# A change to a kernel

A Trainium2 kernel in raw Bass. Each change is traced through the code before it is run; then its result is given, and at the end why.

## The inputs

From the reference program:

~~~python
D_MODEL = 2048
BATCH = 1
SEQ = 256
DEPTH = 1
CONV_CH = 1024
CONV_K = 31
N_HEADS = 8
QK_NOPE = 128
QK_ROPE = 64
V_HEAD = 128
QK_HEAD = QK_NOPE + QK_ROPE
Q_LORA = 768
KV_LORA = 512
ATTN_CH = N_HEADS * V_HEAD
MIX_WIDTH = CONV_CH + ATTN_CH
IN_COLS = 2 * CONV_CH + Q_LORA + KV_LORA + QK_ROPE
ROPE_THETA = 10000.0
Q_BLOCK = 128
D_FF = ((8 * D_MODEL // 3 + 255) // 256) * 256
EPS = 1e-6
POOL_WIDTH = D_MODEL // 2
POOL_WINDOWS = (2, 4, 8, 16)
POOL_GROUP = POOL_WIDTH // len(POOL_WINDOWS)
LRU_WIDTH = D_MODEL // 2
LRU_HEADS = 8
LRU_HEAD_DIM = LRU_WIDTH // LRU_HEADS
CONV_WIDTH = 4
LRU_C = 8.0
MIX_WIDTH_2 = POOL_WIDTH + LRU_WIDTH
IN_PROJ_WIDTH = POOL_WIDTH + 2 * LRU_WIDTH
PEER_HEADS = 8
PEER_N_KEYS = 128
PEER_N_EXPERTS = PEER_N_KEYS * PEER_N_KEYS
PEER_D_KEY = 256
PEER_HALF = PEER_D_KEY // 2
PEER_TOPK = 16
PEER_CHUNK = 128
_drawn_inputs = setup_inputs
def setup_inputs(seed=0):
    out = dict(first_inputs(seed))
    for name, value in second_inputs(seed + 1).items():
        if name != "x":
            out[name + "_2"] = value
    return out
def setup_inputs(seed=0):
    import zlib
    import numpy as np
    out = dict(_drawn_inputs(seed))
    spreads = {}
    factors = {'conv_ln_b': 3.154,
     'norm1_g_2': 3.928,
     'pool_b_2': 7.617,
     'pool_scale_2': 18.987,
     'conv_b_2': 12.506,
     'gate_a_b_2': 64.0,
     'gate_x_b_2': 50.406,
     'norm2_g_2': 30.272,
     'norm_f_g_2': 7.851}
    for name, (base, spread) in spreads.items():
        noise = np.random.default_rng([zlib.crc32(name.encode()), seed]).standard_normal(out[name].shape)
        drawn = base * np.exp(spread * noise) if base else spread * noise
        out[name] = __import__('jax').numpy.asarray(drawn.astype(out[name].dtype))
    for name, factor in factors.items():
        out[name] = (out[name] * factor).astype(out[name].dtype)
    return out
~~~

## The kernel

This version passes the check below. Parts that the changes do not touch are left out, as marked.

~~~python
from contextlib import ExitStack
import numpy as np
import concourse.bass as bass
from concourse import mybir
ALU = mybir.AluOpType
ACT = mybir.ActivationFunctionType
AX = mybir.AxisListType
F32 = mybir.dt.float32
F32R = mybir.dt.float32r
I32 = mybir.dt.int32
U32 = mybir.dt.uint32
P = 128
S = 256
TT = S // P
D = 2048
DT = D // P
# ... lines 17 to 21 left out
QK = NOPE + ROPE
QLT = 768 // P
# ... lines 24 to 31 left out
WMAX = max(POOL_WINDOWS)
LRU_C = 8.0
LCONV = 4
PH = 8
NKEY = 128
TOPK = 16
HSLOTS = TT * TOPK
# ... lines 39 to 81 stand in the diff
HCH = 16
CHUNKS = [(c, min(HCH, FT - c)) for c in range(0, FT, HCH)]
def unit_plan():
    seq = [("in1", 26, True), ("kraw", 1, False), ("ukv", HEADS // 2, False), ("uq", HEADS, False), ("out1", 16, True)]
    for j, (_, n) in enumerate(CHUNKS):
# ... lines 87 to 93 left out
        for _ in range(n):
# ... lines 95 to 102 left out
UNIT0, PIECE0, PLAIN0, FREE, LOADS = unit_plan()
NORMS = (("x", 16), ("kv", KVT), ("q", QLT), ("ln", CT), ("conv", CT), ("attn", 8), ("post", 16),
         ("ffn", 16), ("postf", 16), ("n1", 16), ("n2", 16))
NI = {name: n for n, (name, _) in enumerate(NORMS)}
# ... lines 107 to 119 left out
def param_columns():
    at, col = {}, 0
    for tile in PARAM_TILES:
        for name, rows in tile:
# ... lines 124 to 126 left out
def build(nc, A, out):
    PC, NPARAM = param_columns()
    with ExitStack() as ctx:
        def sem(name):
            return ctx.enter_context(nc.semaphore(name))
        base = -(-nc.sbuf_base // 64) * 64
        place = {}
        at = base
# ... lines 135 to 138 left out
        def sb(name, region, start, shape, dt=F32):
            return nc.alloc_sbuf_tensor_at(name, shape, dt, offset=place[region] + 4 * start)
        raw = sb("raw", "raw", 0, [P, RING, UNIT])
# ... lines 142 to 144 left out
        xhi, xlo = x_split[:, :, 0, :], x_split[:, :, 1, :]
        res = sb("res", "res", 0, [P, DT, S])
        tmp = sb("tmp", "tmp", 0, [P, DT, S])
        mix = sb("mix", "mix", 0, [P, DT, S])
        r_at = [0]
        def keep(name, shape, dt=F32):
            n = int(np.prod(shape[1:]))
            t = sb(name, "rest", r_at[0], shape, dt)
            r_at[0] += -(-n // 8) * 8
            assert r_at[0] <= 4736
            return t
# ... lines 156 to 175 stand in the diff
        conv_u = sb("conv_u", "arena", 2048, [P, CT, CPAD + S])
        q_lat = sb("q_lat", "arena", 4336, [P, QLT, S])
        kv_lat = sb("kv_lat", "arena", 5872, [P, KVT, S])
        k_raw = sb("k_raw", "arena", 6896, [P, S])
        sig = sb("sig", "arena", 7152, [P, 2, 2, S])
        sq_ln = sb("sq_ln", "arena", 2048, [P, CT, S])
# ... lines 182 to 195 left out
        LPAD = LCONV - 1
# ... lines 197 to 205 left out
        l_m = tmp[:, 8:16, :]
        l_r = mix[:, 8:16, :]
        acc = sb("acc", "arena", 0, [P, TT, D])
        keysT = sb("keysT", "tmp", 0, [P, 2 * PH, NKEY])
        gain_d = sb("gain_d", "arena", TT * D + 2 * PH * NKEY, [P, D])
        W0 = UNIT0["out2"] + 16
# ... lines 212 to 219 stand in the diff
        wq = [sb(f"wq{m}", region, start, [P, KU, 2, P]) for m, (region, start) in enumerate(wq_homes)]
        qh = sq_r
        sc = [sb(f"sc{t}", "xhi", t * 2 * PH * NKEY, [P, PH, 2, NKEY]) for t in range(TT)]
        work = sb("work", "spare", 0, [P, 2, NKEY])
        cand = sb("cand", "spare", 256, [P, TOPK * TOPK])
        cand2 = sb("cand2", "spare", 512, [P, TOPK * TOPK])
# ... lines 226 to 231 left out
        cposf = sb("cposf", "spare", 928, [P, 2, TOPK])
        pl_all = ctx.enter_context(nc.psum_tensor("pl", [P, 2048], F32))
        pg_all = ctx.enter_context(nc.psum_tensor("pg", [P, 2048], F32))
        pl = [pl_all[:, n * 512:(n + 1) * 512] for n in range(4)]
        pg = [pg_all[:, n * 512:(n + 1) * 512] for n in range(4)]
# ... lines 237 to 247 left out
        slot_full = [sem(f"slot_full{n}") for n in range(RING)]
# ... lines 249 to 330 left out
        wq_in += [s for s in [sem(f"wq_in{n}") for n in range(1, PH)] for _ in range(2)]
# ... lines 332 to 337 left out
        sel_max = sem("sel_max")
        sel_exp = sem("sel_exp")
        sel_ready = sem("sel_ready")
# ... lines 341 to 352 stand in the diff
        weight_ready = sem("weight_ready")
        z_ready = sem("z_ready")
        fin_sq = sem("fin_sq")
        fin_inv = sem("fin_inv")
        fin_rstd = sem("fin_rstd")
        fin_out = sem("fin_out")
        stored = sem("stored")
        dve_step = sem("dve_step")
# ... lines 361 to 366 stand in the diff
            return sum(k for m, k in NORMS[:n] if m not in LATE)
        def two_tiles(a, g, i=None):
            return a[:, 2 * g:2 * g + 2, :] if i is None else a[:, bass.ds(i * 4 + 2 * g, 2), :]
# ... lines 370 to 380 left out
        def in2_unit(g):
            name, first = ("in2a", 0) if g < 8 else ("in2b", 8) if g < 11 else ("in2c", 11)
# ... lines 383 to 385 left out
        def _(sp):
            for c in range(4):
                sp.dma_start(res[:, 4 * c:4 * c + 4, :], A["x"][:, 4 * c:4 * c + 4, :]).then_inc(x_in[c], 16)
            sp.dma_start(par[:], A["par"]).then_inc(par_in, 16)
            def slot_free(unit, i=None, step=0):
                if unit < RING:
                    return
                split, count = FREE[unit - RING]
                s = w_lo if split else plain_used
                if i is None:
                    sp.wait_ge(s, count)
                else:
                    sp.wait_ge(s, i * step + (count - step))
            def split_unit(unit, src, k=KU):
                dst = raw[:, unit % RING, 0:k * CG].rearrange("p (k c) -> p k c", k=k)
                sp.dma_start(dst, src).then_inc(slot_full[unit % RING], 16)
# ... lines 402 to 407 left out
            def groups(unit, n, parts, halves_first=False):
# ... lines 409 to 413 left out
                with sp.Fori(1, n) as i:
                    for j, (w, cols, step, k0, k) in enumerate(parts):
                        for half in range(2):
                            u = unit + 2 * j + half
                            slot_free(u + RING, i, 8)
                            src = w[0, (k0 + half * k) * P:(k0 + (half + 1) * k) * P, bass.ds(i * step + cols, CG)]
# ... lines 420 to 425 left out
            for n in range(HEADS // 2):
# ... lines 427 to 429 left out
                sp.dma_start(plain(u, KVT, c), block_of(A["w_ukv"], 0, KVT, n * c, c)).then_inc(slot_full[u % RING], 16)
            for m in range(HEADS):
# ... lines 432 to 434 left out
                for a in range(2):
                    for at, c, m in ((a * NOPE, 0, NOPE), (2 * NOPE + a * ROPE, NOPE, ROPE)):
                        src = block_of(A["w_uq"], half * QLT // 2, QLT // 2, (2 * n + a) * QK + c, m)
                        sp.dma_start(w[:, :, at:at + m], src).then_inc(slot_full[u % RING], 16)
# ... lines 439 to 448 left out
            for n, w in enumerate(("gate_a_w_2", "gate_x_w_2")):
                u = UNIT0["gates"] + n
                slot_free(u)
                sp.dma_start(plain(u, 8, P), A[w][0].rearrange("h p c -> p h c")).then_inc(slot_full[u % RING], 16)
            for n in range(8, 12):
                if n == 11:
                    u = UNIT0["pool"]
                    slot_free(u)
                    sp.dma_start(plain(u, 4, 2, 2 * P), A["pool_w_2"][0].rearrange("g (k p) c -> p g k c", p=P))\
                        .then_inc(slot_full[u % RING], 16)
                group(in2_unit(n), A["w_in_2"], IN2_COLS[n])
            groups(UNIT0["out2"], 4, [(A["w_out_2"], j * CG, 2 * CG, 0, KU) for j in range(2)])
            sp.wait_ge(lru_y, 8)
            sp.dma_start(gain_d[:], A["norm2_g_2"].broadcast_to([P, D])).then_inc(zgain_in, 16)
            sp.wait_ge(pool_done, 4)
            sp.dma_start(keysT[:], A["peer_keys_2"]).then_inc(keys_in, 16)
            for m in range(15):
                if 3 <= m < 7:
                    slot_free(W0 + m - 3)
                elif m == 7:
                    sp.wait_ge(piece_used, PIECE0["out2"] + 32)
# ... lines 470 to 477 stand in the diff
                    sp.dma_start(out[0, t * P:(t + 1) * P, q * 512:(q + 1) * 512], acc[:, t, q * 512:(q + 1) * 512])\
                        .then_inc(stored, 16)
            sp.wait_ge(stored, 4 * 16 * TT)
        @block.gpsimd
        def _(pool):
            steps = [0]
            def link(ins):
                steps[0] += 1
                ins.then_inc(const_step, 1)
                pool.wait_ge(const_step, steps[0])
            nc.gpsimd.memset(ones[:], 1.0).then_inc(const_ready, 1)
# ... lines 489 to 491 left out
            HR = ROPE // 2
            link(nc.gpsimd.memset(rotT[:], 0.0))
            for c in range(0, P, HR):
                second = c // HR % 2
                cols = rotT[:, c:c + HR]
                last = nc.gpsimd.affine_select(out=cols, in_=cols, compare_op=ALU.not_equal, fill=1.0 if second else -1.0,
                                               base=HR - c if second else -HR - c, pattern=[[-1, HR]], channel_multiplier=1)
            last.then_inc(const_ready, 1)
            for i in range(HR):
                f = float(np.float32(ROPE_THETA) ** np.float32(-2.0 * i / ROPE))
                last = nc.gpsimd.memset(freq_row[0:1, :].rearrange("p (a b) -> p a b", b=HR)[:, :, i:i + 1], f)
            last.then_inc(const_ready, 1)
            link(nc.gpsimd.memset(mask[:], 0.0))
            link(nc.gpsimd.affine_select(out=mask[:, 0, :], in_=mask[:, 0, :], compare_op=ALU.is_ge, fill=MASKED,
                                         base=0, pattern=[[-1, P]], channel_multiplier=1))
# ... lines 507 to 514 stand in the diff
                n = sq_count(NI[name], -1)
                if m:
                    pool.wait_ge(norm_sum, NI[ADDED[m - 1]] + 1)
# ... lines 518 to 521 left out
                with pool.Fori(1, 3) as i:
                    for j in range(2):
                        pool.wait_ge(norm_sq, i * 2 + (n + j + 1))
                        pool.sem_inc(pool_step, 1)
# ... lines 526 to 528 left out
                        pool.sem_inc(pool_step, 1)
# ... lines 530 to 532 left out
            for j, (table, t, n, k) in enumerate(ROW_ORDER):
                b, _, _, before = ROW_PLAN[j]
                if j == 0:
                    pool.wait_ge(sel_first, 1)
                elif (table == "u" and k == 0) or j == 8:
                    pool.wait_ge(sel_ready, t * PH + n + 1)
                if j == 0:
                    pool.wait_ge(tok_r, 8)
                if j in ROWS_FREE:
                    pool.wait_ge(wq_used, ROWS_FREE[j])
                if before:
# ... lines 544 to 551 stand in the diff
            mm = nc.tensor.matmul
            def norm_total(n, sq, t0=0, t1=None):
                tiles = NORMS[n][1]
# ... lines 555 to 562 left out
            def wide_total(name):
# ... lines 564 to 571 left out
                mm(pnorm, ones[:], last[:, 1, :], start=False, stop=True).then_inc(norm_sum, 1)
# ... lines 573 to 609 left out
            def two_groups(piece, arriving, name, apart=True):
                for x in range(KU):
                    if x % 2 == 0:
                        pe.wait_ge(x_lo, SPLITS[arriving] + x // 2 + 1)
                    for q in range(4):
# ... lines 615 to 618 left out
                        if apart:
                            last = mm(pl[q], w, x_split[:, x].rearrange("p h s -> p (h s)"), start=(x == 0), stop=False,
                                      skip_group_check=True)
# ... lines 622 to 627 left out
                for q in range(4):
                    n = piece + q
                    pe.wait_ge(w_lo, n + 1)
                    for x in range(KU):
                        last = mm(pl[q][:, 0:S], wlo[:, n % 4, x, :], x_split[:, x, 0, :], start=False, stop=False,
                                  skip_group_check=True)
# ... lines 634 to 851 left out
            def queries(n, halves=(0, 1), tokens=range(TT), done=wq_used):
                bank, cols, width = pl[n % 2], tokens[0] * P, len(tokens) * P
                for half in halves:
# ... lines 855 to 858 left out
                    for t in range(KU):
                        for f in range(2):
                            first = half == 0 and t == 0 and f == 0 and tokens[0] == 0
# ... lines 862 to 879 left out
            def token_rows(t):
                pe.wait_ge(norm_inv, NI["n2"] + 1)
                for m in range(4 * t, 4 * t + 4):
# ... lines 883 to 889 left out
                    bank = pg[f4] if t == 0 else pl[3 - m % 2]
# ... lines 891 to 912 left out
                    peer_scores(n - 1)
            peer_scores(PH - 1)
            def add_row(t, n, k):
# ... lines 916 to 951 stand in the diff
            def copy(o, i):
                return nc.scalar.activation(o, i, ACT.Copy)
            def four(bank):
                return bank[:].rearrange("p (a b) -> p a b", a=4)
            def two(bank):
                return bank[:].rearrange("p (a b) -> p a b", a=2)
            def norm_squares(n, src, sq):
                tiles = NORMS[n][1]
                for t in range(0, tiles, 4):
                    e = min(t + 4, tiles)
                    activation(sq[:, t:e, :], src[:, t:e, :], ACT.Square).then_inc(norm_sq, 1)
            def norm_root(n):
# ... lines 964 to 966 left out
                activation(rstd[:], invms[:], ACT.Sqrt).then_inc(norm_rstd, 1)
            def weights_hi(unit, piece, k=KU, i=None, step=0, halves=(0, 1), after=None, parts=(0, 1)):
                for half in halves:
                    u = unit + half
                    act.wait_ge(slot_full[u % RING], landed(u) if i is None else i * (2 * step) + landed(u))
                    w = raw[:, u % RING, 0:k * CG].rearrange("p (k f c) -> p k f c", k=k, f=2)
                    for f in parts:
# ... lines 974 to 978 left out
                        copy(whi[:, n % 4, 0:k, :], w[:, :, f, :]).then_inc(w_hi, 1)
            def input_hi(ready, gain, unit, piece, after):
                def square(t):
                    activation(tmp[:, t:t + 2, :], res[:, t:t + 2, :], ACT.Square).then_inc(norm_sq, 1)
                for t in range(0, DT, 2):
# ... lines 984 to 987 left out
                    activation(xhi[:, t + 1, :], res[:, t + 1, :], ACT.Copy, scale=col(gain, t + 1)).then_inc(x_hi, 1)
# ... lines 989 to 1008 left out
            def in1_out(g):
                act.wait_ge(piece_used, PIECE0["in1"] + 4 * (g + 1))
                a, b = PAIRS[g % 2]
                if g < 8:
                    j = g // 2
                    if g % 2 == 0:
                        dst, fn = conv_a[:, 2 * j:2 * j + 2, :], ACT.Copy
                    else:
                        dst, fn = sig[:, j % 2], ACT.Sigmoid
                        if j >= 2:
                            act.wait_ge(u_ready, j - 1)
                else:
                    j = g - 8
                    dst, fn = (kv_lat[:, 2 * j:2 * j + 2, :] if j < 2 else q_lat[:, 2 * j - 4:2 * j - 2, :]), ACT.Copy
# ... lines 1023 to 1283 left out
            def score_copy(n, tokens=range(TT)):
                act.wait_ge(sc_done, 1 if n == 0 and tokens[0] == 0 else n + 2)
                bank = four(pl[2 + n % 2])
                for t in tokens:
                    copy(sc[t][:, n], bank[:, 2 * t:2 * t + 2]).then_inc(sc_ready, 1)
            def gate_exp(t, n):
                act.wait_ge(sel_max, t * PH + n + 1)
                at = t * HROWS + n * TOPK
                g = gate[:, at:at + TOPK]
                activation(g, g, ACT.Exp, scale=small[:, 56 + t:57 + t]).then_inc(sel_exp, 1)
            def gelu_dots(pair):
                act.wait_ge(dot_done, (pair + 1) * 2 * TOPK)
                d = dots[:, pair * 2 * TOPK:(pair + 1) * 2 * TOPK]
                activation(d, d, ACT.Gelu_apprx_tanh).then_inc(act_ready, 1)
            def weight_matrix(t, n, k):
                at = ROW_PLAN[ROW_AT["v", t, n, k]][2]
                if k <= 1:
                    act.wait_ge(weight_ready, t * PH // 2 + n // 2 + 1)
                if at > 4:
                    act.wait_ge(row_added, at - 4)
                c = t * HROWS + n * TOPK + k
                activation(diag[:, (at - 1) % 4, :], ident[:], ACT.Copy, scale=dots[:, c:c + 1]).then_inc(diag_ready, 1)
            def final_root(t):
                act.wait_ge(fin_inv, t + 1)
                activation(small[:, 36 + t:37 + t], small[:, 34 + t:35 + t], ACT.Sqrt).then_inc(fin_rstd, 1)
# ... lines 1309 to 1311 left out
            copy(small[:, 56:56 + TT], pl[3][:, 0:TT * P].rearrange("p (t c) -> p t c", t=TT)[:, :, 0]).then_inc(rstd_tok, 1)
            for m in range(8):
                act.wait_ge(tok_T, m + 1)
                t, f4 = m // 4, m % 4
                copy(acc[:, t, f4 * 512:(f4 + 1) * 512], pg[f4] if t == 0 else pl[3 - m % 2]).then_inc(tok_r, 1)
# ... lines 1317 to 1321 left out
            for n in range(3, PH):
# ... lines 1323 to 1326 left out
                if n == 5:
                    gate_exp(0, 0)
                    gate_exp(0, 1)
# ... lines 1330 to 1357 stand in the diff
            V = nc.vector
            steps = [0]
            def link(ins):
                steps[0] += 1
                ins.then_inc(dve_step, 1)
                dve.wait_ge(dve_step, steps[0])
# ... lines 1364 to 1794 left out
            def wide(ap, axis, shape):
                return ap.unsqueeze(axis).broadcast_to(shape)
# ... lines 1797 to 1817 left out
            def choose(t, n):
# ... lines 1819 to 1821 left out
                link(V.tensor_scalar(cposi[:, 1, :], ci, 15, None, ALU.bitwise_and))
                at = t * HROWS + n * TOPK
                V.tensor_tensor(gate[:, at:at + TOPK], ctop[:], ctop[:, 0:1].broadcast_to([P, TOPK]), ALU.subtract)\
# ... lines 1825 to 1831 stand in the diff
                link(last)
                for half in range(2):
# ... lines 1834 to 1843 stand in the diff
                at = t * HROWS + n * TOPK + k
                dve.wait_ge(row_full[b], 16 * use)
                V.tensor_tensor_reduce(row[b][:], row[b][:], z_tok[:], 1.0, 0.0, ALU.mult, ALU.add, dots[:, at:at + 1])\
                    .then_inc(dot_done, 1)
            def sum_row(n, k):
                b, use, count, _ = ROW_PLAN[ROW_AT["v", 1, n, k]]
                at = HROWS + n * TOPK + k
# ... lines 1851 to 1858 stand in the diff
                g3 = gate[:, first:first + 2 * TOPK].rearrange("p (s k) -> p s k", k=TOPK)
                dve.wait_ge(sel_exp, 2 * pair + 2)
                link(V.tensor_reduce(s2, g3, AX.X, ALU.add))
                link(V.reciprocal(s2, s2))
                link(V.tensor_tensor(g3, g3, wide(s2, 2, [P, 2, TOPK]), ALU.mult))
                dve.wait_ge(act_ready, pair + 1)
                w = slice(first, first + 2 * TOPK)
                V.tensor_tensor(dots[:, w], gate[:, w], dots[:, w], ALU.mult).then_inc(weight_ready, 1)
            def final_scale(t):
                link(V.tensor_scalar(small[:, 34 + t:35 + t], small[:, 32 + t:33 + t], 1.0 / D, EPS, ALU.mult, ALU.add))
                V.reciprocal(small[:, 34 + t:35 + t], small[:, 34 + t:35 + t]).then_inc(fin_inv, 1)
            def final_rows(t):
                dve.wait_ge(gain_ready, 1)
# ... lines 1872 to 1878 stand in the diff
                ci = cpos[:, m].bitcast(I32)
                V.tensor_scalar(cposi[:, 0, m], ci, 4, None, ALU.logical_shift_right)
                link(V.tensor_scalar(cposi[:, 1, m], ci, 15, None, ALU.bitwise_and))
                link(V.tensor_copy(cposf[:, :, m], cposi[:, :, m]))
# ... lines 1883 to 1897 stand in the diff
            link(V.match_replace(cand2[:], ctop[:, 0:8], cand[:], NEG))
            experts(0, 8, [work[:, m, :].rearrange("p (k j) -> p k j", k=8) for m in range(2)], sel_first)
            link(V.max(ctop[:, 8:16], cand2[:]))
            link(V.max_index(cpos[:, 8:16], ctop[:, 8:16], cand2[:]))
            V.tensor_tensor(gate[:, 0:TOPK], ctop[:], ctop[:, 0:1].broadcast_to([P, TOPK]), ALU.subtract).then_inc(sel_max, 1)
            experts(8, 16, [work[:, m, :].rearrange("p (k j) -> p k j", k=8) for m in range(2)], sel_ready)
            dve.wait_ge(sel_ready, 1)
# ... lines 1905 to 1907 left out
            V.scalar_tensor_tensor(z_tok[:], z_tok[:], small[:, 56:57], gain_d[:], ALU.mult, ALU.mult).then_inc(z_ready, 1)
            dve.wait_ge(z_ready, 1)
            for i in range(2 * PH):
                t, n = divmod(i, PH)
                if i == PH:
                    dve.wait_ge(tok_r, 8)
                    dve.wait_ge(dot_done, HROWS)
                    V.scalar_tensor_tensor(z_tok[:], acc[:, 1, :], small[:, 57:58], gain_d[:], ALU.mult, ALU.mult)\
                        .then_inc(z_ready, 1)
                    dve.wait_ge(z_ready, 2)
                for k in range(TOPK):
                    product(t, n, k)
                    if k == 1 and i % 2 == 0 and i:
                        row_weights(i // 2 - 1)
                    if k == (3 if i else 8) and i + 1 < 2 * PH:
# ... lines 1923 to 1957 stand in the diff
        return w[k0 * P:(k0 + k) * P, c:c + width].reshape(k, P, width).transpose(1, 0, 2)
    a["x"] = a["x"][0].T.reshape(DT, P, S).transpose(1, 0, 2)
    a["conv_w_lo"], a["conv_w_hi"] = a["conv_w"][:, 0:16], a["conv_w"][:, 16:CONV_K]
    a["par"] = np.concatenate([a[name][0].reshape(rows, P).T for tile in PARAM_TILES for name, rows in tile], 1)
    w = a["w_in"][0]
    units = [block(w, half * KU, KU, c, CG).reshape(P, UNIT) for c in IN1_COLS for half in range(2)]
    k = block(w, 0, DT, 2 * CONV_CH + (QLT + KVT) * P, ROPE)
    units.append(np.concatenate([k, k], 2).reshape(P, UNIT))
    a["w_in"] = np.stack(units)
# ... lines 1967 to 1972 stand in the diff
    from concourse.bass_utils import run_bass_kernel_spmd
    nc = bacc.Bacc("TRN2", target_bir_lowering=False, num_devices=1)
    arrays, args = {}, {}
# ... lines 1976 to 1984 left out
~~~

## The check

Each version is built for the chip and then run in the instruction-level simulator with its race detector on. The run must end, and the outputs must be finite and agree with the reference within bounds. A version can fail by a data race, a semaphore race, a deadlock, NaN or inf, wrong values, a read of memory that it has not written, or a refusal by the build. The simulator fills memory that was never written with NaN and refuses most reads of bytes that still belong to an earlier tile.

## Change 1, to the kernel above

~~~diff
--- before.py
+++ after.py
@@ -39,43 +39,60 @@
 SLOTS = PH * HSLOTS
 NEG = -3.0e38
 HROWS = PH * TOPK
-LAG = 2
+DENSE = 768
+GATHERED = D - DENSE
+EARLY = 100
+PRODUCTS = TT * HROWS
 def row_order():
-    blocks = [(t, n) for t in range(TT) for n in range(PH)]
-    order = []
-    for i in range(len(blocks) + LAG):
-        for k in range(TOPK):
-            if i < len(blocks):
-                order.append(("u", *blocks[i], k))
-            if i >= LAG:
-                order.append(("v", *blocks[i - LAG], k))
-    return order
+    products = [("u", t, n, k) for t in range(TT) for n in range(PH) for k in range(TOPK)]
+    sums = [("v", t, n, k) for t in range(TT) for n in range(PH) for k in range(TOPK)]
+    order, taken, first = [], 0, 2 * TOPK
+    for j, what in enumerate(products):
+        order.append(what)
+        if (j + 1 - first) * EARLY >= (taken + 1) * (PRODUCTS - first):
+            order.append(sums[taken])
+            taken += 1
+    return order + sums[taken:]
 def row_user(table, t, n, k):
     if table == "u":
         return "dot"
-    return "sum" if t == TT - 1 and n >= PH - LAG and k % 2 == 0 else "add"
+    return "sum" if t else "add"
 ROW_ORDER = row_order()
 ROW_AT = {what: j for j, what in enumerate(ROW_ORDER)}
-ROWS_ALL = 17
+SCATTERED = ROW_AT["u", 1, 0, 8]
+LATER = PRODUCTS + EARLY
 ROWS_AT = {0: range(2), 2: range(2, 4), 8: range(4, 6), 20: range(6, 7), 24: range(7, 9), 31: range(9, 11), 37: range(11, 13),
-           43: range(13, ROWS_ALL)}
+           43: range(13, 17), SCATTERED: range(17, 18), LATER: range(18, 24)}
+ROWS_LEFT = {SCATTERED: (4, 5, 6, 7, 8, 11, 12, 13, 14), LATER: range(18)}
 ROWS_FREE = {2: 1, 8: 2, 20: 4, 24: 5, 31: 6, 37: 7, 43: PH}
+ROWS_ALL = 24
+ROWS_FROM = {21: 3, 22: 3}
+ROWS_SIGNAL = {b: b if b < 18 else b - 14 for b in range(ROWS_ALL)}
 def row_buffers():
     before, uses, count, plan = {}, {}, {}, []
     ring, base = [], 0
     for j, what in enumerate(ROW_ORDER):
         if j in ROWS_AT:
             turn = (j - base) % len(ring) if ring else 0
-            ring, base = [*ROWS_AT[j], *ring[turn:], *ring[:turn]], j
+            kept = [b for b in [*ring[turn:], *ring[:turn]] if b not in ROWS_LEFT.get(j, ())]
+            ring, base = [*ROWS_AT[j], *kept], j
         b = ring[(j - base) % len(ring)]
-        uses[b] = uses.get(b, 0) + 1
+        signal = ROWS_SIGNAL[b]
+        uses[signal] = uses.get(signal, 0) + 1
         user = row_user(*what)
         count[user] = count.get(user, 0) + 1
-        plan.append((b, uses[b], count[user], before.get(b)))
+        plan.append((b, uses[signal], count[user], before.get(b, before.get(ROWS_FROM.get(b)))))
         before[b] = (user, count[user])
     return plan
 ROW_PLAN = row_buffers()
+GROUP = 4
+GROUPS = P // GROUP
+TURNED = TOPK * (PH + 1)
+def group_after(u, first):
+    g, rest = divmod(u - first, 3)
+    return g if rest == 0 and 0 <= g < GROUPS else None
 RING = 4
+TILE_HOMES = RING
 UNIT = 2048
 KU = 8
 CG = 256
@@ -156,20 +173,24 @@
         par = keep("par", [P, NPARAM])
         ident = keep("ident", [P, P])
         ones = keep("ones", [P, P])
+        choice_at = r_at[0]
         rotT = keep("rotT", [P, P])
         freq_row = keep("freq_row", [1, P])
         mask = keep("mask", [P, 3, P])
+        turned_at = r_at[0]
         meansq = keep("meansq", [P, S])
         invms = keep("invms", [P, S])
         rstd = keep("rstd", [P, S])
         small = keep("small", [P, 64])
         halfpi = keep("halfpi", [P, 1])
-        iota16 = keep("iota16", [P, TOPK])
+        iota = keep("iota", [P, P])
+        iota16 = iota[:, 0:TOPK]
         gate = keep("gate", [P, SLOTS])
         expert = keep("expert", [P, SLOTS], I32)
         dots = keep("dots", [P, SLOTS])
         sq_sum_at = r_at[0]
         sq_sum = keep("sq_sum", [P, 2, S])
+        sq_r_at = r_at[0]
         sq_r = keep("sq_r", [P, 2, 2, S])
         CPAD = CONV_K - 1
         conv_a = sb("conv_a", "arena", 0, [P, CT, S])
@@ -212,8 +233,21 @@
         ring = [("raw", (W0 + m) % RING * UNIT) for m in range(4)]
         homes = [("res", 0), ("res", D), ("tmp", D), ("arena", 2 * D), ("arena", 4 * D), ring[0]]
         homes += [("whi", 0), ("whi", D), ("wlo", 0), ("xlo", 0), ("xlo", D), ("wlo", D), ring[1]]
-        homes += [ring[2], ring[3], ("mix", 0), ("mix", D)]
+        homes += [ring[2], ring[3], ("mix", 0), ("mix", D), ("tmp", 0)]
         row = [sb(f"row{n}", region, start, [P, D]) for n, (region, start) in enumerate(homes)]
+        homes = [("xhi", 0), ("xhi", GATHERED), ("xhi", 2 * GATHERED), ("arena", 2 * D + 2 * GATHERED),
+                 ("arena", 2 * D), ("arena", 2 * D + GATHERED)]
+        homes = [homes[m] for m in (0, 1, 2, 4, 5, 3)]
+        row += [sb(f"row{len(row) + n}", region, start, [P, GATHERED]) for n, (region, start) in enumerate(homes)]
+        choice = sb("choice", "rest", choice_at, [P, TT, 2, HROWS])
+        turned = sb("turned", "rest", turned_at, [P, 3, P])
+        hot_a = sb("hot_a", "arena", 4 * D, [P, 2, GROUP, NKEY])
+        hot_b = sb("hot_b", "arena", 4 * D + 2 * GROUP * NKEY, [P, 2, GROUP, NKEY])
+        spread = [sb(f"spread{t}", region, 0, [P, NKEY, P]) for t, region in enumerate(("raw", "xlo"))]
+        tile_homes = [("rest", sq_r_at), ("spare", 0), ("arena", 4 * D), ("arena", 4 * D + DENSE)]
+        v_tile = [sb(f"v_tile{m}", region, start, [P, DENSE]) for m, (region, start) in enumerate(tile_homes)]
+        gain_row = sb("gain_row", "arena", 4 * D, [P, D])
+        scrap = sb("scrap", "raw", 0, [P, D])
         diag = sb("diag", "rest", sq_sum_at, [P, 4, P])
         wq_homes = [("tmp", D), ("arena", 2 * D), ("arena", 4 * D), *ring, ("whi", 0), ("whi", D), ("wlo", 0)]
         wq_homes += [("xlo", 0), ("xlo", D), ("wlo", D), *ring[1:]]
@@ -341,12 +375,21 @@
         gain_in = sem("gain_in")
         gain_ready = sem("gain_ready")
         pool_step = sem("pool_step")
-        row_full = [sem(f"row_full{n}") for n in range(ROWS_ALL)]
+        row_signal = [sem(f"row_full{n}") for n in range(18)]
+        row_full = [row_signal[ROWS_SIGNAL[n]] for n in range(ROWS_ALL)]
         dot_done = sem("dot_done")
         row_added = sem("row_added")
         row_summed = sem("row_summed")
+        turned_done = sem("turned_done")
+        turned_ready = sem("turned_ready")
+        hot_ready = sem("hot_ready")
+        hot_used = sem("hot_used")
+        spread_ready = sem("spread_ready")
+        tile_full = slot_full
+        tile_used = sem("tile_used")
+        dense_done = sem("dense_done")
+        sums_ready = sem("sums_ready")
         diag_ready = sem("diag_ready")
-        last_added = sem("last_added")
         y_ready = sem("y_ready")
         used_by = {"dot": dot_done, "add": row_added, "sum": row_summed}
         act_ready = sem("act_ready")
@@ -361,6 +404,8 @@
         const_step = sem("const_step")
         def landed(unit):
             return 16 * LOADS[unit]
+        def tile_landed(m):
+            return 16 * (max(LOADS[u] for u in range(len(LOADS)) if u % RING == m % TILE_HOMES) + m // TILE_HOMES + 1)
         def sq_count(n, t4):
             return sum(8 if m in WIDE else -(-k // 4) for m, k in NORMS[:n]) + t4 + 1
         def tiles_before(n):
@@ -470,8 +515,15 @@
                 elif m >= 13:
                     sp.wait_ge(wq_used, 3)
                 sp.dma_start(wq[m][:].rearrange("p k f c -> p (k f c)"), A["peer_wq_2"][m]).then_inc(wq_in[m], 16)
-            sp.wait_ge(z_ready, TT)
-            sp.dma_start(gain_d[0:1, :], A["norm_f_g_2"].rearrange("(a n) -> a n", a=1)).then_inc(gain_in, 16)
+            sp.wait_ge(sel_ready, TT * PH)
+            for m in range(NKEY):
+                if m == 2:
+                    sp.wait_ge(hot_used, TT * GROUPS)
+                elif m >= TILE_HOMES:
+                    sp.wait_ge(tile_used, m - TILE_HOMES + 1)
+                sp.dma_start(v_tile[m % TILE_HOMES][:], A["peer_v_dense"][m]).then_inc(tile_full[m % TILE_HOMES], 16)
+            sp.wait_ge(tile_used, NKEY)
+            sp.dma_start(gain_row[0:1, :], A["norm_f_g_2"].rearrange("(a n) -> a n", a=1)).then_inc(gain_in, 16)
             for t in range(TT):
                 for q in range(4):
                     sp.wait_ge(fin_out, 4 * t + q + 1)
@@ -507,8 +559,8 @@
             nc.gpsimd.affine_select(out=mask[:, 2, :], in_=mask[:, 2, :], compare_op=ALU.is_ge, fill=MASKED,
                                     base=0, pattern=[[-1, P]], channel_multiplier=1).then_inc(const_ready, 1)
             nc.gpsimd.memset(halfpi[:], float(np.pi / 2)).then_inc(const_ready, 1)
-            for k in range(TOPK):
-                last = nc.gpsimd.memset(iota16[:, k:k + 1], float(k))
+            for k in range(P):
+                last = nc.gpsimd.memset(iota[:, k:k + 1], float(k))
             last.then_inc(const_ready, 1)
             for m, name in enumerate(ADDED):
                 sq = {"post": mix, "postf": mix}.get(name)
@@ -544,8 +596,8 @@
                     user, count = before
                     pool.wait_ge(used_by[user], count)
                 at = t * HROWS + n * TOPK + k
-                nc.gpsimd.indirect_dma_start(row[b][:], None, A["peer_u_2" if table == "u" else "peer_v_2"][0],
-                                             bass.IndirectOffsetOnAxis(ap=expert[:, at:at + 1], axis=0))\
+                dst, rows = (row[b][:], A["peer_u_2"][0]) if table == "u" else (row[b][:, 0:GATHERED], A["peer_v_rows"])
+                nc.gpsimd.indirect_dma_start(dst, None, rows, bass.IndirectOffsetOnAxis(ap=expert[:, at:at + 1], axis=0))\
                     .then_inc(row_full[b], 16)
         @block.tensor
         def _(pe):
@@ -916,36 +968,64 @@
                 b, use, at, _ = ROW_PLAN[ROW_AT["v", t, n, k]]
                 pe.wait_ge(diag_ready, at)
                 pe.wait_ge(row_full[b], 16 * use)
-                final = t == 1 and (n, k) == (PH - 1, TOPK - 1)
-                before_final = t == 1 and (n, k) == (PH - 1, TOPK - 3)
-                for q in (0, 1, 2) if final else (3, 0, 1, 2):
-                    last = mm(pl[q], diag[:, (at - 1) % 4, :], row[b][:, q * 512:(q + 1) * 512],
-                              start=(t == 1 and n == 0 and k == 0),
-                              stop=(final or t == 0 and (n, k) == (PH - 1, TOPK - 1) or before_final and q == 3),
-                              skip_group_check=True)
-                    if final or before_final and q == 3:
-                        last.then_inc(last_added, 1)
-                if not final:
-                    last.then_inc(row_added, 1)
+                for c, width in ((DENSE, 256), (1024, 512), (1536, 512)):
+                    last = mm(pl_all[:, c:c + width], diag[:, (at - 1) % 4, :], row[b][:, c - DENSE:c - DENSE + width],
+                              start=False, stop=(n, k) == (PH - 1, TOPK - 1), skip_group_check=True)
+                last.then_inc(row_added, 1)
+            def turn(t):
+                pe.wait_ge(weight_ready, PH // 2 * (t + 1))
+                if t:
+                    pe.wait_ge(spread_ready, GROUPS)
+                for m, src in enumerate((choice[:, t, 0, :], choice[:, t, 1, :], dots[:, t * HROWS:(t + 1) * HROWS])):
+                    last = nc.tensor.transpose(pl[0][:, m * P:(m + 1) * P], src, ident[:])
+                last.then_inc(turned_done, 1)
+            def spread_group(t, g):
+                n = t * GROUPS + g
+                pe.wait_ge(hot_ready, n + 1)
+                if g > t:
+                    pe.wait_ge(spread_ready, n - t)
+                bank = pg[0] if t and g % 2 else pl[0]
+                for c in range(GROUP):
+                    last = mm(bank[:, c * NKEY:(c + 1) * NKEY], hot_a[:, n % 2, c, :], hot_b[:, n % 2, c, :], start=True, stop=True)
+                last.then_inc(hot_used, 1)
+            def dense(m):
+                pe.wait_ge(tile_full[m % TILE_HOMES], tile_landed(m))
+                for t in range(TT):
+                    for c, width in ((0, 512), (512, DENSE - 512)):
+                        last = mm(pg_all[:, t * 1024 + c:t * 1024 + c + width], spread[t][:, m, :],
+                                  v_tile[m % TILE_HOMES][:, c:c + width], start=(m == 0), stop=(m == NKEY - 1), skip_group_check=True)
+                last.then_inc(tile_used, 1)
             def gain_rows():
                 pe.wait_ge(gain_in, 16)
-                pe.wait_ge(dot_done, 2 * HROWS)
+                pe.wait_ge(sums_ready, 1)
                 for q in range(4):
-                    last = mm(pg[q], ones[0:1, :], gain_d[0:1, q * 512:(q + 1) * 512], start=True, stop=True)
+                    last = mm(pl[q], ones[0:1, :], gain_row[0:1, q * 512:(q + 1) * 512], start=True, stop=True)
                 last.then_inc(gain_ready, 1)
             pe.wait_ge(sc_ready, 2 * PH)
-            for q in range(4):
-                mm(pl[q], ident[:], acc[:, 0, q * 512:(q + 1) * 512], start=True, stop=False, skip_group_check=True)
-            for n in range(PH):
-                for k in range(TOPK):
-                    add_row(0, n, k)
-            pe.wait_ge(fin_sq, 1)
-            for n in range(PH):
-                if n == PH - LAG + 1:
-                    gain_rows()
-                for k in range(TOPK):
-                    if row_user("v", 1, n, k) == "add":
-                        add_row(1, n, k)
+            for c, width in ((DENSE, 256), (1024, 512), (1536, 512)):
+                mm(pl_all[:, c:c + width], ident[:], acc[:, 0, c:c + width], start=True, stop=False, skip_group_check=True)
+            u = 0
+            for table, t, n, k in ROW_ORDER[:LATER + 12]:
+                if table == "v":
+                    add_row(t, n, k)
+                    continue
+                if u == TURNED:
+                    turn(0)
+                g = group_after(u, TURNED + 8)
+                if g is not None:
+                    spread_group(0, g)
+                u += 1
+            turn(1)
+            for g in range(GROUPS):
+                if g % 2 == 0:
+                    add_row(*ROW_ORDER[LATER + 12 + g // 2][1:])
+                spread_group(1, g)
+            pe.wait_ge(spread_ready, TT * GROUPS)
+            for m in range(NKEY):
+                dense(m)
+            pe.wait_ge(tile_used, NKEY)
+            pe.sem_inc(dense_done, 1)
+            gain_rows()
         @block.scalar
         def _(act):
             activation = nc.scalar.activation
@@ -1330,28 +1410,49 @@
                 if n == 6:
                     gelu_dots(0)
             score_copy(PH - 1)
-            for i in range(2 * PH + LAG):
-                if i == PH + LAG:
-                    act.wait_ge(row_added, HROWS)
-                    copy(acc[:, 0, :], pl_all[:]).then_inc(y_ready, 1)
-                    act.wait_ge(y_ready, 1)
-                    activation(pl_all[:], acc[:, 0, :], ACT.Square, accum_out=small[:, 32:33]).then_inc(fin_sq, 1)
-                if i % 2 == 0 and 4 <= i <= 2 * PH:
+            def turned_copy(t):
+                act.wait_ge(turned_done, t + 1)
+                copy(turned[:], pl[0][:, 0:3 * P].rearrange("p (m c) -> p m c", m=3)).then_inc(turned_ready, 1)
+            def spread_copy(t, g):
+                act.wait_ge(hot_used, t * GROUPS + g + 1)
+                bank = pg[0] if t and g % 2 else pl[0]
+                copy(spread[t][:, :, g * GROUP:(g + 1) * GROUP].rearrange("p i c -> p c i"),
+                     bank[:].rearrange("p (c i) -> p c i", c=GROUP)).then_inc(spread_ready, 1)
+            u = 0
+            for table, t, n, k in ROW_ORDER[:LATER + 12]:
+                if table == "v":
+                    weight_matrix(t, n, k)
+                    continue
+                i = u // TOPK
+                if k == 0 and i % 2 == 0 and i >= 4:
                     gelu_dots(i // 2 - 1)
-                if i == 2 * PH:
-                    activation(small[:, 60:61], halfpi[:], ACT.Sqrt)
-                t, n = divmod(i - LAG, PH)
-                for k in range(TOPK):
-                    if i >= LAG and row_user("v", t, n, k) == "add":
-                        weight_matrix(t, n, k)
-                    if k == 9 and 2 <= i + 1 < 2 * PH:
-                        gate_exp(*divmod(i + 1, PH))
-                    if k == 7 and i == PH + LAG:
-                        final_root(0)
-            for m, q in enumerate((3, 0, 1, 2)):
-                act.wait_ge(y_ready, m + 2)
-                activation(pl[q], acc[:, 1, q * 512:(q + 1) * 512], ACT.Square, accum_out=small[:, 40 + q:41 + q])\
-                    .then_inc(fin_sq, 1)
+                if k == 9 and 2 <= i + 1 < 2 * PH:
+                    gate_exp(*divmod(i + 1, PH))
+                if u == TURNED:
+                    turned_copy(0)
+                g = group_after(u, TURNED + 8)
+                if g is not None:
+                    spread_copy(0, g)
+                u += 1
+            gelu_dots(PH - 1)
+            activation(small[:, 60:61], halfpi[:], ACT.Sqrt)
+            turned_copy(1)
+            for g in range(GROUPS):
+                if g % 2 == 0:
+                    weight_matrix(*ROW_ORDER[LATER + 12 + g // 2][1:])
+                spread_copy(1, g)
+            act.wait_ge(row_added, HROWS)
+            copy(acc[:, 0, DENSE:], pl_all[:, DENSE:]).then_inc(sums_ready, 1)
+            act.wait_ge(sums_ready, 1)
+            act.wait_ge(y_ready, 1)
+            activation(scrap[:], acc[:, 0, :], ACT.Square, accum_out=small[:, 32:33]).then_inc(fin_sq, 1)
+            act.wait_ge(y_ready, 2)
+            activation(scrap[:, 0:DENSE], acc[:, 1, 0:DENSE], ACT.Square, accum_out=small[:, 40:41]).then_inc(fin_sq, 1)
+            final_root(0)
+            for m in range(2):
+                c = slice(DENSE + m * GATHERED // 2, DENSE + (m + 1) * GATHERED // 2)
+                act.wait_ge(row_summed, HROWS + m)
+                activation(scrap[:, c], acc[:, 1, c], ACT.Square, accum_out=small[:, 41 + m:42 + m]).then_inc(fin_sq, 1)
             final_root(1)
         @block.vector
         def _(dve):
@@ -1825,7 +1926,7 @@
                     .then_inc(sel_max, 1)
                 link(V.tensor_copy(cposf[:], cposi[:]))
                 full = [P, TOPK, TOPK]
-                j16 = iota16[:].unsqueeze(1).broadcast_to(full)
+                j16 = iota16.unsqueeze(1).broadcast_to(full)
                 picks = [c_[:].rearrange("p (k j) -> p k j", k=TOPK) for c_ in (cand, cand2)]
                 for half in range(2):
                     last = V.tensor_tensor(picks[half], wide(cposf[:, half, :], 2, full), j16, ALU.is_equal)
@@ -1834,10 +1935,10 @@
                     last = V.tensor_tensor(picks[half], picks[half], wide(top_f[:, half, :], 1, full), ALU.mult)
                 link(last)
                 for half in range(2):
-                    last = V.tensor_reduce(cposf[:, half, :], picks[half], AX.X, ALU.add)
+                    last = V.tensor_reduce(choice[:, t, half, n * TOPK:(n + 1) * TOPK], picks[half], AX.X, ALU.add)
                 link(last)
-                V.scalar_tensor_tensor(expert[:, at:at + TOPK], cposf[:, 0, :], float(NKEY), cposf[:, 1, :],
-                                       ALU.mult, ALU.add).then_inc(sel_ready, 1)
+                first, second = (choice[:, t, half, n * TOPK:(n + 1) * TOPK] for half in range(2))
+                V.scalar_tensor_tensor(expert[:, at:at + TOPK], first, float(NKEY), second, ALU.mult, ALU.add).then_inc(sel_ready, 1)
                 dve.wait_ge(sel_ready, t * PH + n + 1)
             def product(t, n, k):
                 b, use, _, _ = ROW_PLAN[ROW_AT["u", t, n, k]]
@@ -1851,8 +1952,31 @@
                 dve.wait_ge(row_full[b], 16 * use)
                 if count > 1:
                     dve.wait_ge(row_summed, count - 1)
-                V.scalar_tensor_tensor(acc[:, 1, :], row[b][:], dots[:, at:at + 1], acc[:, 1, :], ALU.mult, ALU.add)\
-                    .then_inc(row_summed, 1)
+                halves = 2 if count == HROWS else 1
+                for m in range(halves):
+                    c, w = m * GATHERED // halves, GATHERED // halves
+                    a = acc[:, 1, DENSE + c:DENSE + c + w]
+                    V.scalar_tensor_tensor(a, row[b][:, c:c + w], dots[:, at:at + 1], a, ALU.mult, ALU.add).then_inc(row_summed, 1)
+            def hot_group(t, g):
+                n = t * GROUPS + g
+                if n == 0:
+                    dve.wait_ge(row_added, sum(ROW_ORDER[j][0] == "v" for j in range(SCATTERED)))
+                if g == 0:
+                    dve.wait_ge(turned_ready, t + 1)
+                if n >= 2:
+                    dve.wait_ge(hot_used, n - 1)
+                full = [P, GROUP, NKEY]
+                V.tensor_tensor(hot_a[:, n % 2], iota[:].unsqueeze(1).broadcast_to(full),
+                                wide(turned[:, 0, g * GROUP:(g + 1) * GROUP], 2, full), ALU.is_equal)
+                for c in range(GROUP):
+                    token = g * GROUP + c
+                    last = V.tensor_scalar(hot_b[:, n % 2, c, :], iota[:], turned[:, 1, token:token + 1],
+                                           turned[:, 2, token:token + 1], ALU.is_equal, ALU.mult)
+                last.then_inc(hot_ready, 1)
+            def add_dense(t):
+                dve.wait_ge(dense_done, 1)
+                a = acc[:, t, 0:DENSE]
+                V.tensor_tensor(a, a, pg_all[:, t * 1024:t * 1024 + DENSE], ALU.add).then_inc(y_ready, 1)
             def row_weights(pair):
                 first = pair * 2 * TOPK
                 s2 = small[:, 8 * (pair % 2):8 * (pair % 2) + 2]
@@ -1872,7 +1996,7 @@
                 dve.wait_ge(fin_rstd, t + 1)
                 for q in range(4):
                     c = slice(q * 512, (q + 1) * 512)
-                    V.scalar_tensor_tensor(acc[:, t, c], acc[:, t, c], small[:, 36 + t:37 + t], pg_all[:, c], ALU.mult, ALU.mult)\
+                    V.scalar_tensor_tensor(acc[:, t, c], acc[:, t, c], small[:, 36 + t:37 + t], pl_all[:, c], ALU.mult, ALU.mult)\
                         .then_inc(fin_out, 1)
             def experts(n_first, n_last, halves, done):
                 m = slice(n_first, n_last)
@@ -1883,15 +2007,16 @@
                 full = [P, n_last - n_first, TOPK]
                 for half in range(2):
                     last = V.tensor_tensor(halves[half], wide(cposf[:, half, m], 2, full),
-                                           iota16[:].unsqueeze(1).broadcast_to(full), ALU.is_equal)
+                                           iota16.unsqueeze(1).broadcast_to(full), ALU.is_equal)
                 link(last)
                 for half in range(2):
                     last = V.tensor_tensor(halves[half], halves[half], wide(top_f[:, half, :], 1, full), ALU.mult)
                 link(last)
                 for half in range(2):
-                    last = V.tensor_reduce(cposf[:, half, m], halves[half], AX.X, ALU.add)
+                    last = V.tensor_reduce(choice[:, 0, half, m], halves[half], AX.X, ALU.add)
                 link(last)
-                V.scalar_tensor_tensor(expert[:, m], cposf[:, 0, m], float(NKEY), cposf[:, 1, m], ALU.mult, ALU.add).then_inc(done, 1)
+                V.scalar_tensor_tensor(expert[:, m], choice[:, 0, 0, m], float(NKEY), choice[:, 0, 1, m], ALU.mult, ALU.add)\
+                    .then_inc(done, 1)
             best_keys(0, 0)
             link(V.max(ctop[:, 0:8], cand[:]))
             V.max_index(cpos[:, 0:8], ctop[:, 0:8], cand[:])
@@ -1923,35 +2048,30 @@
                         best_keys(*divmod(i + 1, PH))
                     if k == (6 if i else 10) and i + 1 < 2 * PH:
                         choose(*divmod(i + 1, PH))
-                    if i == PH + LAG and k == 4:
+                    g = group_after(i * TOPK + k, TURNED + 4)
+                    if g is not None:
+                        hot_group(0, g)
+            row_weights(PH - 1)
+            dve.wait_ge(weight_ready, PH)
+            for g in range(GROUPS):
+                hot_group(1, g)
+            for n in range(PH):
+                for k in range(TOPK):
+                    sum_row(n, k)
+                    if (n, k) == (PH - 1, 7):
+                        add_dense(0)
+                        add_dense(1)
+                    if (n, k) == (PH - 1, 11):
                         dve.wait_ge(fin_sq, 1)
                         final_scale(0)
-            row_weights(PH - 1)
-            dve.wait_ge(weight_ready, PH)
-            for n in range(PH - LAG, PH):
-                for k in range(TOPK):
-                    if row_user("v", 1, n, k) == "sum":
-                        sum_row(n, k)
-                if n == PH - LAG + 1:
-                    final_rows(0)
-            b, use, _, _ = ROW_PLAN[ROW_AT["v", 1, PH - 1, TOPK - 1]]
-            c = slice(3 * 512, 4 * 512)
-            dve.wait_ge(row_full[b], 16 * use)
-            dve.wait_ge(row_summed, LAG * TOPK // 2)
-            V.scalar_tensor_tensor(acc[:, 1, c], row[b][:, c], dots[:, 2 * HROWS - 1:2 * HROWS], acc[:, 1, c], ALU.mult, ALU.add)\
-                .then_inc(row_summed, 1)
-            dve.wait_ge(row_summed, LAG * TOPK // 2 + 1)
-            for m, q in enumerate((3, 0, 1, 2)):
-                c = slice(q * 512, (q + 1) * 512)
-                dve.wait_ge(last_added, m + 1)
-                V.tensor_tensor(acc[:, 1, c], acc[:, 1, c], pl[q], ALU.add).then_inc(y_ready, 1)
-            dve.wait_ge(fin_sq, 5)
-            link(V.tensor_reduce(small[:, 33:34], small[:, 40:44], AX.X, ALU.add))
+            dve.wait_ge(fin_sq, 4)
+            link(V.tensor_reduce(small[:, 33:34], small[:, 40:43], AX.X, ALU.add))
             final_scale(1)
+            final_rows(0)
             final_rows(1)
 _INS = ['x', 'positions', 'par', 'w_in', 'w_uq', 'w_ukv', 'w_out', 'w_gate', 'w_up', 'w_down', 'w_in_2', 'pool_w_2',
-        'gate_a_w_2', 'gate_x_w_2', 'w_out_2', 'norm2_g_2', 'peer_wq_2', 'peer_keys_2', 'peer_u_2', 'peer_v_2',
-        'norm_f_g_2']
+        'gate_a_w_2', 'gate_x_w_2', 'w_out_2', 'norm2_g_2', 'peer_wq_2', 'peer_keys_2', 'peer_u_2', 'peer_v_dense',
+        'peer_v_rows', 'norm_f_g_2']
 def laid_out(inputs):
     a = {name: np.asarray(v) for name, v in inputs.items()}
     def block(w, k0, k, c, width):
@@ -1967,6 +2087,9 @@
     w = a["peer_wq_2"][0]
     a["peer_wq_2"] = np.stack([block(w, m % 2 * KU, KU, m // 2 * CG, CG).reshape(P, UNIT) for m in range(2 * PH)])
     a["peer_keys_2"] = np.concatenate([a[name][0].transpose(2, 0, 1) for name in ("peer_keys1_2", "peer_keys2_2")], 1)
+    v = a["peer_v_2"][0]
+    a["peer_v_dense"] = v[:, 0:DENSE].reshape(NKEY, NKEY, DENSE).transpose(1, 0, 2)
+    a["peer_v_rows"] = v[:, DENSE:]
     return a
 def kernel(**inputs):
     import concourse.bacc as bacc
~~~

### Trace

1. Hunks in order.
 - Row planning: `row_order`, 24 row buffers, `ROWS_LEFT`, `ROWS_FROM`, `ROWS_SIGNAL` (rows 18..23 use signals 4..9).
 - SBUF: `choice`, `turned`, `iota` 128 wide, `hot_a/b`, `spread`, `v_tile`, `gain_row`, `scrap`.
 - Semaphores: 18 `row_signal`, plus turned, hot, spread, tile and dense ones; `last_added` goes.
 - SP: 128 dense tiles on `slot_full`, then the gain row.
 - Pool: wider iota; v gathers of 1280 columns.
 - PE: `add_row` on columns 768..2047 of `pl_all`; `turn`, `spread_group`, `dense` on `pl[0]` and `pg_all`.
 - ACT: turned and spread copies, squares into `scrap`.
 - DVE: `choice`, `hot_group`, all t=1 sums, `add_dense`.
 - Host: `peer_v_dense`, `peer_v_rows`.

2. Order counts. A sum follows product p when (p-31)*100 >= (taken+1)*224. The first is at p=34; by p=255 exactly 100 are taken, so `LATER` = 356 is the first trailing sum. PE and ACT walk `ROW_ORDER[:368]`: 256 products, 112 sums. Even g in 0..30 adds entries 368..383, 16 more, giving 128 `row_added`. That meets `act.wait_ge(row_added, HROWS)`.

3. Do the weights exist in time? Sum 0 at p=34 needs pair 0, made by `row_weights(0)` at i=2, k=1 (u=33). Sum 32 at p=105 needs pair 1, made at u=65. `turn(0)` at u=144 needs `weight_ready` 4, made at u=129. No cycle appears.

4. Hot and spread handshake. `hot_group(0,g)` follows u=148+3g; PE and ACT reach it at u=152+3g. DVE waits `hot_used` n-1 before reusing half n%2. For t=0, PE waits `spread_ready` g before rewriting `pl[0]`. For t=1, g=0 uses `pl[0]` after `hot_ready` 33, itself behind `turned_ready` 2; g=1 uses fresh `pg[0]`; g=2 waits 33. The last, g=31, waits 62, the copy of g=29. All close.

5. PSUM groups. `add_row` touches bank 1 from column 768 and banks 2, 3; turns and spreads use bank 0, so their `start` clears other bits. `dense` starts once in each of pg banks 0..3. `gain_rows` rewrites `pl` only after `sums_ready`, the ACT copy out of it.

6. Spread content. hot_a.T @ hot_b gives [first key, second key], copied to `spread[t][:, second, token]`. Tile m is v rows with second key m, partition = first key. `float(NKEY)` times first plus second is the expert, so the axes agree. The operands are fp32 in SBUF with 128 output partitions.

7. Homes. hot_a/b take arena 8192..10239, which is row 4, dropped at `SCATTERED`; DVE waits `row_added` 46 first. Tiles 2, 3 lie there and tile 2 waits `hot_used` 64. Tile 1 takes spare 0..767 (work, cand, cand2) after `sel_ready` 16; tile 0 is 768 of the 1024 floats of `sq_r`. `choice` needs 512 of the 640 floats of rotT, freq_row and mask; `turned` 384 of the 512 of meansq and invms. The region order that `spread` spans, and the exact `par` width in the 4736 assert, are left out.

8. Rows 22 and 23 overlap `gain_d` (arena 6144..8191). Is its last reader, the t=1 `z_tok` op, finished? DVE waits `z_ready` 2 before any t=1 product, and Pool has waited on `dot_done` counts far above 128 by then. Ordered.

9. Endgame. The last `sum_row` increments twice, so `row_summed` reaches 129 and ACT's 128 and 129 mark the halves. `fin_sq` reaches 1+1+2 = 4, matching DVE. `final_scale(0)` needs only `fin_sq` 1, and ACT's wait for `y_ready` 2 is met at (7,7). `scrap` overwrites spread[0] after `y_ready` 1, which follows `dense_done`.

10. Shared row signals. `ROWS_SIGNAL` gives rows 18..22 signals 4..8, whose old rows leave at `SCATTERED`, and row 23 signal 9, whose old row 9 stays until `LATER`. When is row 9 last filled? The ring by hand:
 - j=8: [4,5,0,1,2,3]; j=20: [6,4,5,0,1,2,3]; j=24: [7,8,1,2,3,6,4,5,0].
 - j=31: [9,10,5,0,7,8,1,2,3,6,4]; j=37: [11,12,1,2,3,6,4,9,10,5,0,7,8].
 - j=43: [13,14,15,16,4,9,10,5,0,7,8,11,12,1,2,3,6].
 - `SCATTERED`: product 136 after 46 sums is j=182; turn = 139 % 17 = 3; kept [16,9,10,0,1,2,3,15]; ring [17,16,9,10,0,1,2,3,15].
 - j=355: (355-182) % 9 = 2, so row 9, holding sum 99. j=351 has index 7, row 3, product 253.

11. From 356 the ring is 18..23, so row 23 is filled first at j=361. Pool waits between: rows 18, 19, 20 have no `before`; rows 21 and 22 fall back through `ROWS_FROM` to row 3, `dot_done` >= 254; row 23 is in neither `before` nor `ROWS_FROM`, so `if before:` is skipped. Product 253 completing says nothing about the gather at j=355. The first wait on `row_added` for row 18's reuse is at j=362, too late.

12. Consequence: gathers j=355 (row 9) and j=361 (row 23) can be in flight together, both doing `.then_inc(row_full[b], 16)` on `row_signal[9]`. PE at sum 99 waits `row_full[9]` for 16*use, and increments of the row 23 gather can help meet it. The Trainium skill's DMA page says completion is not ordered per issuing engine, and that two DMAs in flight on one semaphore let such a wait pass before the first landed. The next wait, 16*(use+1), needs both and does not protect the first.

13. Other signals: the last fills of rows 4..8 are before j=182, and Pool's later dot and add waits cover their consumers. `slot_full` for tiles has one load in flight per slot, because `tile_used` m-3 precedes the reuse. Only signal 9 is open.

14. Weighing: memory, banks and counts close on the printed lines. The one fault is signal 9 shared by rows 9 and 23 six gathers apart with no ordering wait. A detector that treats one queue's gathers as ordered would miss it; otherwise a semaphore race on PE's wait for sum 99 is the forecast.

Verdict before the run: it fails with a semaphore race (chance of passing: 35 in 100).

### Result

The version failed with a semaphore race.

~~~text
SemaphoreRace: PE (I-8302) waits for semaphore $224 row_full9 >= 464, which can be met by Pool (I-2755) (incremented it to 464) and also by Pool (I-2775) (incremented it to 480): on hardware the wait may pass after either.
~~~

## Trying a fix

Steps 10 to 12 found it: PE's wait for `row_full9` >= 464 is sum 99 on row 9, the signal's 29th fill; the increment to 480 is row 23's first gather. Pool must wait for `row_added` 100, which a `ROWS_FROM` entry supplies without another semaphore.

~~~diff
--- before.py
+++ after.py
@@ -67,5 +67,5 @@
 ROWS_FREE = {2: 1, 8: 2, 20: 4, 24: 5, 31: 6, 37: 7, 43: PH}
 ROWS_ALL = 24
-ROWS_FROM = {21: 3, 22: 3}
+ROWS_FROM = {21: 3, 22: 3, 23: 9}
 ROWS_SIGNAL = {b: b if b < 18 else b - 14 for b in range(ROWS_ALL)}
 def row_buffers():
~~~

Row 23 now falls back to row 9's last user, so Pool waits for `row_added` 100 before the gather at j=361. That count follows PE's wait for 464, so the later increment is ordered after it. Sum 99 needs only earlier rows and the weights of pair 3, so no cycle appears. The patch takes no space and changes no count. A second fault, in left-out region sizes or in the dense stage, remains the main risk. Chance of passing: 80 in 100.

The patched version failed with a data race.

~~~text
RaceCondition: Single-core race (core 0)
WRITE(scrap_139) without proper synchronization with prior op WRITE(scrap_139) which is Activation instruction #1053, but this WRITE is only synchronized with Activation instructions through #1052.
Prior Instruction I-11355 : ACT Activation wait:S[y_ready]>=1 out=[dt.float32@scrap_139_set:[[2048, 128], [1, 2048]], dt.float32@small_65_set+32:[[64, 128], [1, 1]]] in=[dt.float32@acc_101_set:[[4096, 128], [1, 2048]], 0, 1, 0] func=ActivationFunctionType.Square  update:S[fin_sq]++1
Current Instruction I-11357 : ACT Activation wait:S[y_ready]>=2 out=[dt.float32@scrap_139_set:[[2048, 128], [1, 768]], dt.float32@small_65_set+40:[[64, 128], [1, 1]]] in=[dt.float32@acc_101_set+2048:[[4096, 128], [1, 768]], 0, 1, 0] func=ActivationFunctionType.Square  update:S[fin_sq]++1
~~~

### A second try, on top of the first

The first fault is gone: the message now names a data race that it hid. I-11355, the t=0 square, writes all 2048 columns of `scrap`; I-11357, the t=1 square, writes columns 0 to 767 again on the same engine. Its wait, `y_ready` >= 2, covers DVE's `add_dense` and says nothing of the first square, so ACT's second write is synchronized only through #1052. The change's shared `scrap` set this off. The two later squares write columns 768 to 2047, over the same first write; there `final_root(0)` waits for `fin_inv` 1, which follows DVE's wait for `fin_sq` 1. A repair must make ACT see the first square complete. A wait for `fin_sq` 1 before the second square supplies that for all three and needs no further memory.

~~~diff
--- before.py
+++ after.py
@@ -1448,4 +1448,5 @@
             activation(scrap[:], acc[:, 0, :], ACT.Square, accum_out=small[:, 32:33]).then_inc(fin_sq, 1)
             act.wait_ge(y_ready, 2)
+            act.wait_ge(fin_sq, 1)
             activation(scrap[:, 0:DENSE], acc[:, 1, 0:DENSE], ACT.Square, accum_out=small[:, 40:41]).then_inc(fin_sq, 1)
             final_root(0)
~~~

The wait counts the first square's own increment, and the next increment of `fin_sq` comes after it, so both the write order and the count are settled. The first square depends on nothing later in ACT's stream, so no cycle appears. The three later squares cover disjoint columns of `scrap` and separate columns of `small`. The remaining risk is a further fault in the final scaling or the stores, or wrong values from the dense stage. Chance of passing: 80 in 100.

The patched version passed the check.

The check confirms the two waits together; neither was passed alone, and nothing was run on a chip. The patch cures both faults and gives up two overlaps: row 23's first gather with row 9's last, and the ACT squares. "Pool must wait" and "must make ACT see" are too strong: a retired signal for row 23 and a separate scratch area for the t=1 squares would also serve. Sum 99 "needs only" is false: PE first passes `turn(0)` and the t=0 spread groups, still without a cycle.

## Why change 1 failed

Two DMAs that share a semaphore need an order where a wait counts one and not the other: the later increment must follow the wait, or the increments that the wait counted. The Trainium skill's DMA page reports stale data in a trn2 test program that lacked such an order, so a chip is exposed. Before the change each row had its own signal.

The detector also wants a second ACT write to the same SBUF bytes ordered after the first by more than ACT's program order. Before, the t=1 squares followed PE's `pe.wait_ge(fin_sq, 1)` through `last_added` and `y_ready`. No printed line reads `scrap`, so on the printed lines the order of these writes decides no output: the second wait supplies the order that the check asks for and mends no wrong value.

The trace in hindsight. Steps 10 to 12 decided the first failure. Step 14's "The one fault is signal 9" is false, and so is its claim that memory closes "on the printed lines": step 9 ordered `scrap` against `spread[0]` but did not ask about successive ACT writes to the same columns, and the second run failed there. Step 7 rested partly on left-out lines (the region order and the `par` width). The first result settles step 14's doubt whether the detector treats one queue's gathers as ordered: for the increments of these two gathers on one semaphore it does not.

To carry over. When new DMA buffers reuse the semaphores of old ones, compute for each pair the old buffer's last fill and the new buffer's first, and find a wait on the issuing engine that proves the old fill complete before the new one is issued. Then ask of each scratch buffer what orders its successive writes, even on one engine.
